# A change to a kernel

A Trainium2 kernel in raw Bass. Each change is traced through the code before it is run; then its result is given, and at the end why.

## The inputs

From the reference program:

~~~python
D_MODEL = 1024
BATCH = 1
SEQ = 256
DEPTH = 2
HEAD_DIM = 64
MIX_WIDTH = D_MODEL
MOBA_HEADS = 6
MLSTM_HEADS = 4
SWA_Q_HEADS = 6
SWA_KV_HEADS = 2
MOBA_WIDTH = MOBA_HEADS * HEAD_DIM
MLSTM_WIDTH = MLSTM_HEADS * HEAD_DIM
SWA_Q_WIDTH = SWA_Q_HEADS * HEAD_DIM
SWA_KV_WIDTH = SWA_KV_HEADS * HEAD_DIM
MOBA_BLOCK = 256
MOBA_TOPK = 3
MOBA_Q_CHUNK = 64
MLSTM_CHUNK = 64
CONV_WIDTH = 4
SWA_WINDOW = 128
ROPE_THETA = 10000.0
D_FF = 4 * D_MODEL
NORM_EPS = 1e-6
IN_SPLITS = (MOBA_WIDTH, MOBA_WIDTH, MOBA_WIDTH, SWA_Q_WIDTH, SWA_KV_WIDTH, SWA_KV_WIDTH, 2 * MLSTM_WIDTH, MLSTM_WIDTH, MLSTM_WIDTH, MLSTM_HEADS, MLSTM_HEADS)
IN_WIDTH = sum(IN_SPLITS)
GRID_W = 64
NA_HEADS = 8
NA_HEAD_DIM = 64
NA_WIN_ROWS = 8
NA_WIN_COLS = 16
NA_QCOL_BLOCK = NA_WIN_COLS
NA_KCOL_BLOCK = 2 * NA_WIN_COLS
SW_HEADS = 8
SW_KV_HEADS = 2
SW_HEAD_DIM = 64
SW_WINDOW = 128
SW_BLOCK = 128
REL_BUCKETS = 32
REL_MAX_DIST = 128
D_FF_2 = 2816
N_BRANCHES = 2
EPS = 1e-6
NEG = -1e30
def setup_inputs(seed=0):
    out = dict(first_inputs(seed))
    for name, value in second_inputs(seed + 1).items():
        if name != "x":
            out[name + "_2"] = value
    return out
def setup_inputs(seed=0):
    import zlib
    import numpy as np
    out = dict(_drawn_inputs(seed))
    spreads = {}
    factors = {'conv_b': 4.1,
     'igate_b': 8.0,
     'mlstm_norm': 4.509,
     'moba_q_norm': 8.0,
     'moba_k_norm': 8.0,
     'swa_q_norm': 8.0,
     'swa_k_norm': 8.0,
     'swa_sinks': 3.648,
     'ffn1_norm_2': 4.041,
     'mix_norm_2': 4.414,
     'b_gate_2': 8.0,
     'na_q_norm_2': 8.0,
     'na_k_norm_2': 8.0,
     'na_rpb_2': 8.0,
     'sw_q_norm_2': 8.0,
     'sw_k_norm_2': 8.0,
     'sw_sink_2': 8.0,
     't5_rel_table_2': 8.0,
     'ffn2_norm_2': 4.126}
    for name, (base, spread) in spreads.items():
        noise = np.random.default_rng([zlib.crc32(name.encode()), seed]).standard_normal(out[name].shape)
        drawn = base * np.exp(spread * noise) if base else spread * noise
        out[name] = __import__('jax').numpy.asarray(drawn.astype(out[name].dtype))
    for name, factor in factors.items():
        out[name] = (out[name] * factor).astype(out[name].dtype)
    return out
~~~

## The kernel

This version passes the check below. Parts that the changes do not touch are left out, as marked.

~~~python
from contextlib import ExitStack
import numpy as np
import concourse.bass as bass
from concourse import mybir
from concourse.alu_op_type import AluOpType as ALU
F32 = mybir.dt.float32
F32R = mybir.dt.float32r
ACT = mybir.ActivationFunctionType
X = mybir.AxisListType.X
P = 128
S = 256
T = S // P
D = 1024
DC = D // P
DEPTH = 2
HD = 64
# ... lines 17 to 21 left out
MOBA, LSTM, SWA, SWA_KV = 6, 4, 6, 2
# ... lines 23 to 29 left out
ZXI, ZXF, ZLQ, ZQK, ZSQ, ZXV, ZXO, ZMV, ZSV = (sum(WIDTH1[m] for m in ORDER1[:ORDER1.index(n)])
                                               for n in ("xi", "xf", "lq", "mq", "sq", "xv", "xo", "mv", "sv"))
QK1 = 2 * MOBA + SWA + SWA_KV
GRID_W = 64
GRID_H = S // GRID_W
NA, SW, SW_KV = 8, 8, 2
# ... lines 36 to 38 left out
BUCKETS, MAX_DIST = 32, 128
# ... lines 40 to 54 left out
RAW, RING = 3, 4
PROBS = 4
GROUP = 512
C_LN1, C_LN2, C_CONV, C_CONVB, C_IB, C_FB, C1 = 0, 8, 16, 32, 36, 37, 38
C2_FFN1, C2_MIX, C2_FFN2, C2_BG, C2_GAIN, C2 = 0, 8, 16, 24, 40, 44
R_GAIN, R_MN, R_SINK, R1 = 0, 256, 512, 518
# ... lines 61 to 69 left out
OUT_HALF = DC // 2
# ... lines 71 to 114 left out
        self.unit = 0
# ... lines 116 to 121 left out
        before = self.release.get(bank)
        self.release[bank] = released_by
        return n, before
    def mark(self, name, n=1):
        self.marks[name] = self.marks.get(name, 0) + n
        return self.marks[name]
    def at(self, name):
        return self.marks.get(name, 0)
def build(nc, a, out):
    ctx = ExitStack()
    with ctx:
        at = [-(-nc.sbuf_base // 64) * 64]
        def sb(name, shape, dt=F32, offset=None):
# ... lines 135 to 157 left out
        t5_tab = sb("t5_tab", [BUCKETS + 1, SW])
# ... lines 159 to 163 left out
        prow1 = sb("prow1", [P, DEPTH, R1])
        prow2 = sb("prow2", [P, DEPTH, SW])
# ... lines 166 to 169 left out
        rstd_h = sb("rstd_h", [P, 64])
# ... lines 171 to 174 left out
        esum = sb("esum", [P, PROBS, T])
        esink = sb("esink", [P, PROBS, T])
        tot = sb("tot", [P, PROBS, T])
        rinv = sb("rinv", [P, PROBS, T])
# ... lines 179 to 185 left out
        def over(name, shape, dt=F32):
# ... lines 187 to 189 left out
        z1 = over("z1", [P, T, IN1])
        qk = over("qk", [P, T, QK1 * HD])
# ... lines 192 to 199 left out
        t5_rel = sb("t5_rel", [SW, REL], offset=o[0])
        lstm_h = over("lstm_h", [P, T, LSTM * HD])
        assert o[0] <= hidden1
        qk_b = [sb("qk_b0", [P, T, 2 * MOBA * HD], offset=hk1_at),
# ... lines 204 to 206 left out
        lstm_q = sb("lstm_q", [P, T, LSTM * HD], offset=xT_at)
# ... lines 208 to 223 left out
        ones = over("ones", [LSTM, S])
        g_row = over("g_row", [LSTM, 2, S])
        g_u = over("g_u", [LSTM, S])
        assert o[0] <= t5_bias0 + 4 * T * SW * S
# ... lines 228 to 242 left out
        probT1 = sb("prob_t1", [P, PROBS, GROUP], offset=scr0 + 4096)
        mixed = [sb(f"mixed{i}", [P, 2, S], offset=scr0 + 2048 * i) for i in range(2)]
        summed = [sb(f"summed{i}", [P, S], offset=scr0 + 4096 + 1024 * i) for i in range(2)]
        prob = [work[:, i * GROUP:(i + 1) * GROUP] for i in range(PROBS)]
        acc = [ctx.enter_context(nc.psum_tensor(f"acc{i}", [P, GROUP], F32)) for i in range(4)]
        sc = [ctx.enter_context(nc.psum_tensor(f"sc{i}", [P, GROUP], F32)) for i in range(2)]
        tp = [ctx.enter_context(nc.psum_tensor(f"tp{i}", [P, GROUP], F32)) for i in range(2)]
        t5_dram = nc.dram_tensor("t5_by_distance", [SW, REL], F32).ap()
        t5_skew = nc.dram_tensor("t5_skew", [P, T, SW, S], F32).ap()
        na_skew = nc.dram_tensor("na_skew", [DEPTH, P, T, NA, S], F32).ap()
        slab_in = [sem(f"slab_in{i}") for i in range(RAW)]
        names = """x_in base_in const_in na_skewed0 na_skewed1 t5_row t5_out t5_turned t5_in bias_in stored
            unit_hi unit_lo units_used act_chain dve_chain
            tp_full0 tp_full1 acc_full0 acc_full1 acc_full2 acc_full3 sc_full0 sc_full1
            x_new a_hi a_lo sq_ready sq_added ms_ready rstd_ready diag_ready rbc_ready
            part_ready sum_ready pre_ready hid_hi hid_lo gate_ready silu_ready gated_ready
            z_act z_dve zg_ready gain_ready
# ... lines 260 to 266 stand in the diff
        acc_full = [s[f"acc_full{i}"] for i in range(4)]
        na_skewed = [s["na_skewed0"], s["na_skewed1"]]
        sc_full = [s["sc_full0"], s["sc_full1"]]
        act_chain, dve_chain = s["act_chain"], s["dve_chain"]
        LAYER1 = dict(z_act=2 * len(G1), qsq_ready=2, qms_ready=3, qrs_ready=3, tables_ready=1, rope_a_ready=2,
                      rope_b_ready=2, rope_sum=2, qk_ready=2, conv_seen=2, gates_seen=1, gate_abs=1, gate_ln=1,
# ... lines 273 to 279 stand in the diff
                      summed_ready=DC, merged_hi=DC, merged_lo=DC, bias_in=16)
        def wait(eng, what):
            if what is not None:
                eng.wait_ge(what[0], what[1])
        def value(b, name, n):
            return s[name], b.at(name) + n
        def tick(eng, b, chain, ins):
            ins.then_inc(chain, 1)
            eng.wait_ge(chain, b.mark("chain"))
# ... lines 289 to 291 left out
        def act_split(act, b, to):
            while b.made < min(to, len(PLAN)):
                u = b.made
                n, j = width_of(u), u // 2
                if u % 2 == 0:
                    act.wait_ge(slab_in[j % RAW], (j // RAW + 1) * 16)
                if u >= RING:
                    act.wait_ge(s["units_used"], u - RING + 1)
                nc.scalar.activation(w_hi[u % RING][:, 0:n], raw[j % RAW][:, (u % 2) * HALF:(u % 2) * HALF + n],
                                     ACT.Copy).then_inc(s["unit_hi"], 1)
                b.made += 1
        def dve_split(dve, b, to):
            while b.made < min(to, len(PLAN)):
                u = b.made
                n, j = width_of(u), u // 2
                dve.wait_ge(s["unit_hi"], u + 1)
                nc.vector.tensor_tensor(w_lo[u % RING][:, 0:n], raw[j % RAW][:, (u % 2) * HALF:(u % 2) * HALF + n],
                                        w_hi[u % RING][:, 0:n].bitcast(F32), ALU.subtract).then_inc(s["unit_lo"], 1)
                b.made += 1
# ... lines 311 to 340 left out
        def act_chunk(act, b, to, gain, n):
            if b.at("x_new"):
                act.wait_ge(s["x_new"], b.at("x_new"))
# ... lines 344 to 360 left out
        def dve_square(dve, b, n):
# ... lines 362 to 367 left out
            nc.vector.tensor_tensor(sumsq[:, :], sumsq[:, :], sq[n % 2][:, :], ALU.add).then_inc(s["sq_added"], 1)
# ... lines 369 to 391 left out
        def dve_ms(dve, b):
            bank, n, _ = rsum_fill(b)
            dve.wait_ge(tp_full[bank], n)
            nc.vector.tensor_scalar(ms2[:, :], tp[bank][:, 0:2 * T].rearrange("p (t i) -> p t i", i=2)[:, :, 0], 1.0 / D,
                                    EPS, ALU.mult, ALU.add).then_inc(s["ms_ready"], 1)
# ... lines 397 to 402 left out
        def dve_diag(dve, b):
            dve.wait_ge(s["rstd_ready"], b.at("rsum"))
            for t in range(T):
                ins = nc.vector.tensor_scalar(diag[:, t, :], ident[:, :], rstd[:, t:t + 1], None, ALU.mult)
            ins.then_inc(s["diag_ready"], 1)
# ... lines 408 to 454 left out
        def dve_sum(dve, b, to, bank=None):
            bank = (b.mark("tile") - 1) % 4 if bank is None else bank
            n = b.mark("part")
            dve.wait_ge(s["part_ready"], n)
            nc.vector.tensor_tensor(to, acc[bank][:, S:2 * S], part[n % 2][:, :], ALU.add).then_inc(s["sum_ready"], 1)
        def dve_x(dve, b, scale, n):
            bank = (b.mark("tile") - 1) % 4
            dve.wait_ge(s["units_used"], b.unit)
            tick(dve, b, dve_chain, nc.vector.scalar_tensor_tensor(
                out=x[:, n, :], in0=acc[bank][:, 0:S], scalar=scale, in1=x[:, n, :], op0=ALU.mult, op1=ALU.add))
            nc.vector.scalar_tensor_tensor(out=x[:, n, :], in0=acc[bank][:, S:2 * S], scalar=scale, in1=x[:, n, :],
                                           op0=ALU.mult, op1=ALU.add).then_inc(s["x_new"], 1)
            b.mark("x_new")
        def dve_x_half(dve, b, n, units):
            bank = (b.mark("tile") - 1) % 4
            dve.wait_ge(s["units_used"], units)
            nc.vector.tensor_tensor(x[:, n, :], acc[bank][:, 0:S], x[:, n, :], ALU.add).then_inc(s["x_new"], 1)
            b.mark("x_new")
        def pe_tile_half(pe, b, src, released_by, need=None):
# ... lines 474 to 476 left out
            for c in range(DC):
                if need is not None:
# ... lines 479 to 481 left out
        def act_down(act, b, n_units, to, gain):
            for n in range(DC):
                b.unit += n_units
                b.mark("tile")
                b.mark("x_new")
                act_split(act, b, b.unit + RING - 1)
                if to is not None:
                    act_chunk(act, b, to, gain, n)
                    act_square(act, b, n)
        def dve_down(dve, b, n_units, scale, to, gain):
            for n in range(DC):
                b.unit += n_units
                dve_split(dve, b, b.unit + RING - 1)
                dve_x(dve, b, scale, n)
                if to is not None:
                    dve_next(dve, b, to, gain, n)
        X1, X2 = OUT_HALF // 2 + OUT_HALF + DC, 3 * DC
        X_DONE = DEPTH * (X1 + X2)
        blk = ctx.enter_context(nc.Block())
        BASE = (("pcol1", pcol1), ("ident", ident), ("neg_half", half), ("ones_m", ones_m))
        CONSTS = ((pcol2, "pcol2"), (onehot, "onehot"), (rope_c, "rope_c"), (rope_s, "rope_s"), (mask_m, "mask_m"),
                  (mask_s, "mask_s"), (pick, "pick"), (mask_n, "mask_n"), (ones, "ones"))
        n_const = len(CONSTS) + 4
        SKEWS = [(l, r) for l in range(DEPTH) for r in range(GRID_H)]
        SKEW_AT = {SLABS * (i + 1) // 24: lr for i, lr in enumerate(SKEWS)}
        @blk.sync
        def _(sp):
            sp.dma_start(x[:, :, :], a["x"]).then_inc(s["x_in"], 16)
            for name, dst in BASE:
# ... lines 511 to 522 stand in the diff
                    t, i = r // 2, r % 2
                    for kr in range(GRID_H):
                        row = (NA_ROWS - 1 - r + kr) * RPB_W + NA_COLS - 1
                        src = bass.AP(a["rpb"].tensor, l * (NA * RPB_H * RPB_W) + row,
                                      [[RPB_H * RPB_W, NA], [-1, GRID_W], [1, GRID_W]])
                        dst = na_skew[l, i * GRID_W:(i + 1) * GRID_W, t, :, kr * GRID_W:(kr + 1) * GRID_W]
# ... lines 529 to 534 stand in the diff
            sp.wait_ge(s["stored"], 16 * DC)
        RSUM1, BCAST1 = 1, 3
        G_K, G_MOBA, G_SWA, G_X, G_V = range(1, len(G1))
        TYPES1 = (((0, MOBA, 0), (MOBA, MOBA, 1)), ((0, SWA, 2), (SWA, SWA_KV, 3)))
        QK_HEADS = ((0, 2 * MOBA), (2 * MOBA, QK1))
        R1_AT = (0, T * 2 * MOBA, T * QK1)
        HALVES1 = (slice(0, P), slice(P, 3 * P))
        HEADS1 = []
        for i in range(LSTM):
            HEADS1.append(dict(lstm=True, q=i // 2, k=2 + i // 2, v=ZXV + i * HD, h=i))
        for i in range(MOBA):
            HEADS1.append(dict(lstm=False, q=i // 2, k=MOBA // 2 + i // 2, v=ZMV + i * HD, sink=None, chunk=i // 2,
                               mask=mask_m, n=i))
        for i, j in enumerate(SWA_ORDER):
            HEADS1.append(dict(lstm=False, q=MOBA + i // 2, k=MOBA + SWA // 2, v=ZSV + (i % 2) * HD, sink=j,
                               chunk=5 + i // 2, mask=mask_s, n=MOBA + i))
        N1 = len(HEADS1)
        SWA_TURN, Y_TURN = LSTM + 2, LSTM + MOBA
        HEADS2 = []
        for i in range(NA):
            HEADS2.append(dict(q=i // 2, k=i // 2, half=i % 2, v=ZVA + i * HD, sink=None, chunk=i // 2, bias=na_bias,
                               h=i))
        for i, j in enumerate(SW_ORDER):
            HEADS2.append(dict(q=4 + i // 2, k=4, half=i % 2, v=ZVS + (i % 2) * HD, sink=j, chunk=4 + i // 2,
# ... lines 559 to 561 left out
        def fills1(b, l):
# ... lines 563 to 571 left out
            for i in range(0, N1, 2):
# ... lines 573 to 580 left out
                if i == Y_TURN:
                    f["y"] = next_tp(b, value(b, "y_lo", 1))
            for i, hd in enumerate(HEADS1):
# ... lines 584 to 586 left out
        def outs1(b):
            f = {}
            _, before = b.fill(("acc", 0), value(b, "lstm_seen", 1))
# ... lines 590 to 612 left out
        def pe_pairs(pe, b, heads, after_scores, beside):
# ... lines 614 to 626 left out
            def turn(i):
                bank, k, before = fills[i]["tp"]
                wait(pe, value(b, "prob_ready", i + 1))
# ... lines 630 to 660 left out
        def dve_heads(dve, b, heads, beside):
# ... lines 662 to 665 left out
            def first(i):
# ... lines 667 to 672 left out
                for t in range(T):
                    start = HIGHEST if hd["sink"] is None else nsink[:, hd["sink"]:hd["sink"] + 1]
                    ins = nc.vector.tensor_tensor_reduce(prob[p][:, tiles[t]], sc[bank][:, tiles[t]],
                                                         hd["bias"][:, t, hd["h"], :], 1.0, start, ALU.add, ALU.min,
                                                         nmx[:, p, t:t + 1])
                ins.then_inc(s["score_seen"], 1)
            def second(i):
                hd, p = heads[i], i % PROBS
                wait(dve, value(b, "exp_done", i + 1))
                soft_scale(dve, b, hd, p, tiles).then_inc(s["prob_ready"], 1)
# ... lines 683 to 700 left out
        def soft_scale(dve, b, hd, p, tiles):
            total = esum
            if hd["sink"] is not None:
                tick(dve, b, dve_chain, nc.vector.tensor_tensor(tot[:, p, :], esum[:, p, :], esink[:, p, :], ALU.add))
                total = tot
            tick(dve, b, dve_chain, nc.vector.reciprocal(rinv[:, p, :], total[:, p, :]))
            for t in range(T):
                ins = nc.vector.tensor_scalar(prob[p][:, tiles[t]], prob[p][:, tiles[t]], rinv[:, p, t:t + 1], None,
                                              ALU.mult)
            return ins
        def soft_exp(hd, p, sinks, tiles):
            if hd["sink"] is not None:
                nc.scalar.activation(esink[:, p, :], nmx[:, p, :], ACT.Exp, bias=sinks[:, hd["sink"]:hd["sink"] + 1])
            for t in range(T):
                ins = nc.scalar.activation(prob[p][:, tiles[t]], prob[p][:, tiles[t]], ACT.Exp, scale=-1.0,
                                           bias=nmx[:, p, t:t + 1], accum_out=esum[:, p, t:t + 1])
            return ins
        def act_heads(act, b, heads, sinks, beside):
# ... lines 719 to 721 left out
            def exps(i):
                wait(act, value(b, "score_seen", i + 1))
                soft_exp(heads[i], i % PROBS, sinks, tiles).then_inc(s["exp_done"], 1)
# ... lines 725 to 745 left out
        def by_head(t):
            return t.rearrange("p t (h d) -> p t h d", d=HD)
# ... lines 748 to 762 left out
        def pe_layer1(pe, b, l):
# ... lines 764 to 814 left out
            def turn(i):
# ... lines 816 to 820 left out
                else:
                    wait(pe, value(b, "prob_ready", hd["n"] + 1))
# ... lines 823 to 857 left out
            for g, (c0, w) in enumerate(G1[:G_V]):
# ... lines 859 to 880 left out
                if g == G_K and l == 0:
                    pe.wait_ge(s["const_in"], 16 * n_const)
# ... lines 883 to 897 left out
            def out_chunk(c):
# ... lines 899 to 902 left out
                if c in (3, 4):
                    wait(pe, value(b, "y_lo", 1))
                else:
                    pe.wait_ge(s["pair_lo"], pair0 + (c + 1 if c < 3 else c - 1))
                for n in range(OUT_HALF):
                    mm = half_block(u, c % 2 * OUT_HALF + n, act_b, c, acc[2 + n // 2][:, n % 2 * S:(n % 2 + 1) * S],
                                    c == 0 and n % 2 == 0, c == DC - 1)
                    if c == DC - 1 and n == 1:
                        mm.then_inc(s["tile_done"], 1)
# ... lines 912 to 914 left out
            for i in range(0, N1, 2):
                turn(i)
                turn(i + 1)
                if i == 0:
                    scores(2)
                    wait(pe, value(b, "qk_ready", 1))
# ... lines 921 to 924 left out
                if i == SWA_TURN:
                    wait(pe, value(b, "qk_ready", 2))
# ... lines 927 to 936 left out
                if i == Y_TURN:
                    wait(pe, value(b, "y_ready", 1))
# ... lines 939 to 966 left out
                bank, before = tile_bank(b, (s["x_new"], b.mark("x_new")))
# ... lines 968 to 975 left out
        def act_layer1(act, b, l, next_gain):
# ... lines 977 to 983 left out
            def squares(k):
                h0, h1 = QK_HEADS[k]
# ... lines 986 to 995 left out
            def decay_exps(m):
                wait(act, value(b, "d_seen", m + 1))
                for t in range(T):
                    ins = nc.scalar.activation(w1[:, m, HALVES1[t]], w1[:, m, HALVES1[t]], ACT.Exp,
                                               bias=gcol[:, t, 0, m:m + 1], scale=-1.0)
                ins.then_inc(s["w_ready"], 1)
            for g, (c0, w) in enumerate(G1[:G_V]):
# ... lines 1003 to 1011 left out
                if g == G_SWA:
# ... lines 1013 to 1018 left out
                    for m in range(LSTM):
                        decay_exps(m)
                        if m == 1:
                            act_split(act, b, b.unit - n + RING + 1)
                if g == G_X:
                    squares(1)
                act_split(act, b, b.unit + RING - 1)
# ... lines 1026 to 1031 left out
            zxo = z1[:, :, ZXO:ZXO + LSTM * HD]
            wait(act, value(b, "z_act", 2 * G_V))
            nc.scalar.activation(zxo, zxo, ACT.Sigmoid).then_inc(s["xo_ready"], 1)
            def copy(i):
                bank, k, _ = f["turn", i]
                act.wait_ge(tp_full[bank], k)
                nc.scalar.copy(probT1[:, i % PROBS, 0:3 * P], tp[bank][:, 0:3 * P]).then_inc(s["probT_ready"], 1)
# ... lines 1039 to 1043 left out
            def exps(i):
                hd = HEADS1[i]
                wait(act, value(b, "score_seen", hd["n"] + 1))
                soft_exp(hd, i % PROBS, prow1[:, l, R_SINK:R_SINK + SWA], HALVES1).then_inc(s["exp_done"], 1)
            def pair(i):
                bank, k, _, _ = out_banks[i]
                act.wait_ge(acc_full[bank], k)
                nc.scalar.activation(act_b[:, HEADS1[i]["chunk"], 0, :], acc[bank][:, 0:S], ACT.Copy)\
# ... lines 1052 to 1054 left out
            for i in range(0, N1, 2):
# ... lines 1056 to 1065 left out
                if i < Y_TURN:
                    act_split(act, b, u0 + RING + i // 2)
                if i == Y_TURN + 2:
                    act_split(act, b, u0 + RING + Y_TURN // 2)
                if i + PROBS < N1:
                    exps(i + PROBS)
                    exps(i + PROBS + 1)
                if i == LSTM:
                    evict(G_V)
                if i == Y_TURN:
                    bank, k, _ = f["y"]
                    act.wait_ge(tp_full[bank], k)
                    nc.scalar.activation(act_b[:, 3:5, 0, :], tp[bank][:, :].rearrange("p (c s) -> p c s", s=S), ACT.Copy)\
                        .then_inc(s["y_hi"], 1)
            act_split(act, b, u0 + RING + Y_TURN // 2 + 1)
            pair(N1 - 2)
# ... lines 1082 to 1099 stand in the diff
                act.wait_ge(s["pre_ready"], k)
                nc.scalar.activation(h[:, 2 * p:2 * p + 2, 0, :], pre[p % 2][:, :, :], ACT.Square)
                if p >= 2:
                    act.wait_ge(s["hid_lo"], k - 2)
                nc.scalar.activation(sqh[p % 2][:, :, :], pre[p % 2][:, :, :], ACT.Square)\
                    .then_inc(s["hid_hi"], 1)
            for n in range(FC1):
                b.unit += 1
                act_split(act, b, b.unit + RING - 1)
# ... lines 1109 to 1119 left out
        def dve_layer1(dve, b, l, next_gain):
            f = {}
            def gates_in():
                bank, k, _ = f["gates"]
                dve.wait_ge(tp_full[bank], k)
                nc.vector.tensor_scalar(g_in[:, :], tp[bank][0:LSTM, 0:S], pcol1[0:LSTM, l, C_IB:C_IB + 1], None,
                                        ALU.add)
                nc.vector.tensor_scalar(g_f[:, :], tp[bank][0:LSTM, S:2 * S], pcol1[0:LSTM, l, C_FB:C_FB + 1], None,
                                        ALU.add).then_inc(s["gates_seen"], 1)
                wait(dve, value(b, "gates_seen", 1))
                nc.vector.scalar_tensor_tensor(out=g_e[:, :], in0=g_f[:, :], scalar=-1.0, in1=g_f[:, :], op0=ALU.mult,
                                               op1=ALU.min).then_inc(s["gate_abs"], 1)
            def gates_sum():
                wait(dve, value(b, "gate_ln", 1))
                tick(dve, b, dve_chain, nc.vector.scalar_tensor_tensor(
                    out=g_f[:, :], in0=g_f[:, :], scalar=0.0, in1=g_e[:, :], op0=ALU.min, op1=ALU.subtract))
                tick(dve, b, dve_chain, nc.vector.tensor_tensor_scan(g_cum[:, :], ones[:, :], g_f[:, :], 0.0,
                                                                     ALU.mult, ALU.add))
                tick(dve, b, dve_chain, nc.vector.tensor_tensor(g_u[:, :], g_in[:, :], g_cum[:, :], ALU.subtract))
                tick(dve, b, dve_chain, nc.vector.tensor_tensor_scan(g_m[:, :], g_u[:, :], g_u[:, :], 0.0,
                                                                     ALU.max, ALU.max))
                nc.vector.tensor_scalar(g_row[:, 0, :], g_m[:, :], -1.0, None, ALU.mult)
                nc.vector.scalar_tensor_tensor(out=g_row[:, 1, :], in0=g_cum[:, :], scalar=-1.0, in1=g_m[:, :],
                                               op0=ALU.mult, op1=ALU.subtract).then_inc(s["gate_rows"], 1)
# ... lines 1144 to 1148 left out
            def decay(m):
                bank, k, _ = f["d", m]
                dve.wait_ge(tp_full[bank], k)
                nc.vector.tensor_tensor(w1[:, m, :], tp[bank][:, 0:3 * P], mask_m[:, :], ALU.add)\
                    .then_inc(s["d_seen"], 1)
            def taps(i):
                wait(dve, value(b, "conv_seen", i + 1))
                for k in range(TAPS):
                    for c in (2 * i, 2 * i + 1):
                        wcol = pcol1[:, l, C_CONV + c * TAPS + TAPS - 1 - k:C_CONV + c * TAPS + TAPS - k]
                        if k == 0:
                            ins = nc.vector.tensor_scalar(cv1[:, c, :], xT[:, c, :], wcol,
                                                          pcol1[:, l, C_CONVB + c:C_CONVB + c + 1], ALU.mult, ALU.add)
                        else:
                            if c % 2 == 0:
                                wait(dve, value(b, "conv_done", i * TAPS + k))
                            ins = nc.vector.scalar_tensor_tensor(out=cv1[:, c, k:S], in0=xT[:, c, 0:S - k], scalar=wcol,
                                                                 in1=cv1[:, c, k:S], op0=ALU.mult, op1=ALU.add)
                    ins.then_inc(s["conv_done"], 1)
            def mean_squares(k):
                wait(dve, value(b, "qsq_ready", k + 1))
                m0, m1 = R1_AT[k], R1_AT[k + 1]
                tick(dve, b, dve_chain, nc.vector.tensor_reduce(ssq[:, m0:m1].rearrange("p (t h) -> p t h", t=T),
                                                                by_head(sq1[k][:, :, :]), X, ALU.add))
                nc.vector.tensor_scalar(msq[:, m0:m1], ssq[:, m0:m1], 1.0 / HD, EPS, ALU.mult, ALU.add)\
                    .then_inc(s["qms_ready"], 1)
            def rope_a(k):
                wait(dve, value(b, "z_act", 2 * (G_SWA + k)))
                wait(dve, value(b, "tables_ready", 1))
                h0, h1 = QK_HEADS[k]
                for hh, nh, y in TYPES1[k]:
                    zz = by_head(z1[:, :, ZQK + h0 * HD:ZQK + h1 * HD])[:, :, hh:hh + nh, :]
                    for t in range(T):
                        ins = nc.vector.tensor_tensor(by_head(qk[:, :, :])[:, t, h0 + hh:h0 + hh + nh, :], zz[:, t],
                                                      rope_gc[:, t, y:y + 1, :].broadcast_to([P, nh, HD]), ALU.mult)
                ins.then_inc(s["rope_a_ready"], 1)
            def rope_sum(k):
                h0, h1 = QK_HEADS[k]
                to = qk[:, :, h0 * HD:h1 * HD]
                wait(dve, value(b, "rope_a_ready", k + 1))
                wait(dve, value(b, "rope_b_ready", k + 1))
                nc.vector.tensor_tensor(to, to, qk_b[k][:, :, :], ALU.add).then_inc(s["rope_sum"], 1)
            def normalise(k):
                h0, h1 = QK_HEADS[k]
                m0, m1 = R1_AT[k], R1_AT[k + 1]
                to = by_head(qk[:, :, h0 * HD:h1 * HD])
                wait(dve, value(b, "rope_sum", k + 1))
                wait(dve, value(b, "qrs_ready", k + 1))
                r = rstd_h[:, m0:m1].rearrange("p (t h) -> p t h", t=T)
                nc.vector.tensor_tensor(to, to, r.unsqueeze(3).broadcast_to([P, T, h1 - h0, HD]), ALU.mult)\
                    .then_inc(s["qk_ready"], 1)
            def lstm_probs(m):
# ... lines 1201 to 1203 left out
                for t in range(T):
                    ins = nc.vector.scalar_tensor_tensor(out=w1[:, m, HALVES1[t]], in0=sc[bank][:, HALVES1[t]],
                                                         scalar=HD ** -0.5, in1=w1[:, m, HALVES1[t]], op0=ALU.mult,
                                                         op1=ALU.mult, accum_out=den[:, t, m:m + 1])
                ins.then_inc(s["lstm_prob"], 1)
            def first(i):
                hd, p = HEADS1[i], i % PROBS
                bank, k, _ = f["sc", i]
                if i >= LSTM + PROBS:
                    tb, tk, _ = f["turn", i - PROBS]
                    dve.wait_ge(tp_full[tb], tk)
                dve.wait_ge(sc_full[bank], k)
                for t in range(T):
                    start = HIGHEST if hd["sink"] is None else nsink[:, hd["sink"]:hd["sink"] + 1]
                    ins = nc.vector.tensor_tensor_reduce(prob[p][:, HALVES1[t]], sc[bank][:, HALVES1[t]],
# ... lines 1219 to 1228 stand in the diff
                c = HEADS1[i]["chunk"]
                nc.vector.tensor_tensor(act_b[:, c, 1, :], acc[bank][:, 0:S], act_b[:, c, 0, :].bitcast(F32),
                                        ALU.subtract).then_inc(s["pair_lo"], 1)
            m0, m1 = R1_AT[2], R1_AT[2] + T * LSTM
            hh = lstm_h[:, :, :].rearrange("p t (h d) -> p (t h) d", d=HD)
            def y_first():
                wait(dve, value(b, "floor_ready", 1))
                wait(dve, value(b, "lstm_prob", LSTM))
                tick(dve, b, dve_chain, nc.vector.scalar_tensor_tensor(out=dabs[:, :, :], in0=den[:, :, :], scalar=-1.0,
                                                                       in1=den[:, :, :], op0=ALU.mult, op1=ALU.max))
                tick(dve, b, dve_chain, nc.vector.tensor_tensor(dabs[:, :, :], dabs[:, :, :], floor[:, :, :], ALU.max))
                tick(dve, b, dve_chain, nc.vector.reciprocal(drec[:, :, :], dabs[:, :, :]))
                bank, k, _ = out_banks["lstm"]
                dve.wait_ge(acc_full[bank], k)
# ... lines 1243 to 1264 stand in the diff
                if g == 0:
                    dve_split(dve, b, b.unit - n + 2 + RING - 1)
                    dve_ms(dve, b)
                    f = fills1(b, l)
                if g == G_K:
                    dve_split(dve, b, b.unit - n + RING)
                    gates_in()
                    taps(0)
                    dve_split(dve, b, b.unit - n + RING + 1)
                    gates_sum()
                if g == G_MOBA and l == 0:
                    dve.wait_ge(sc_full[0], f["t5"][0])
                    nc.vector.tensor_copy(t5_rel[:, :], sc[0][0:SW, :]).then_inc(s["t5_row"], 1)
                if g == G_MOBA:
                    dve_split(dve, b, b.unit - n + RING)
                    taps(1)
                    dve_split(dve, b, b.unit - n + RING + 2)
                    gate_columns()
                    decay(0)
                if g == G_SWA:
                    if l == 0:
                        dve.wait_ge(s["const_in"], 16 * n_const)
                        for i in range(DEPTH):
                            for y in range(4):
                                ins = nc.vector.tensor_scalar(gain2[:, i, y:y + 1],
                                                              pcol2[:, i, C2_GAIN + y:C2_GAIN + y + 1],
                                                              -HD ** -0.5 if y % 2 == 0 else 1.0, None, ALU.mult)
                        ins.then_inc(s["gain_ready"], 1)
                    nc.vector.tensor_scalar(nsink[:, 0:SWA], prow1[:, l, R_SINK:R_SINK + SWA], -1.0, None, ALU.mult)\
# ... lines 1294 to 1296 left out
                    dve_split(dve, b, b.unit - n + RING)
                    decay(3)
                    mean_squares(0)
                    dve_split(dve, b, b.unit - n + RING + 1)
                    rope_a(0)
                if g == G_X:
                    dve_split(dve, b, b.unit - n + RING)
                    rope_sum(0)
                    dve_split(dve, b, b.unit - n + RING + 1)
                    normalise(0)
                    dve_split(dve, b, b.unit - n + RING + 2)
# ... lines 1308 to 1310 left out
                dve_split(dve, b, b.unit + RING - 1)
            out_banks = outs1(b)
            u0 = b.unit
            for i in range(0, N1, 2):
                if i == 0:
                    lstm_probs(2)
                    lstm_probs(3)
                    mean_squares(1)
                if i + PROBS < N1:
# ... lines 1320 to 1340 stand in the diff
                    nc.vector.tensor_tensor(act_b[:, 3:5, 1, :], tp[bank][:, :].rearrange("p (c s) -> p c s", s=S),
                                            act_b[:, 3:5, 0, :].bitcast(F32), ALU.subtract).then_inc(s["y_lo"], 1)
            dve_split(dve, b, u0 + RING + Y_TURN // 2 + 1)
            pair(N1 - 2)
            gain = pcol1[:, l, C_LN2:C_LN2 + DC]
            b.unit = u0 + DC // 2 + OUT_HALF
            dve_split(dve, b, b.unit + RING - 1)
            def next_chunk(n):
                dve_next(dve, b, act_a, gain, n)
            for m in range(OUT_HALF // 2):
                if m == 0:
                    wait(dve, value(b, "tile_done", 1))
                else:
                    dve.wait_ge(s["units_used"], b.unit)
                xs = x[:, 2 * m:2 * m + 2, :].rearrange("p c s -> p (c s)")
                nc.vector.tensor_tensor(xs, acc[2 + m][:, :], xs, ALU.add).then_inc(s["x_new"], 1)
                b.mark("x_new")
                next_chunk(2 * m)
                next_chunk(2 * m + 1)
# ... lines 1360 to 1366 stand in the diff
                next_chunk(n)
            layer_over(b, LAYER1)
            def pre_of(p):
                wait(dve, (s["rbc_ready"], b.at("bcast")))
                dve.wait_ge(s["sum_ready"], part0 + 2 * p + 2)
                nc.vector.scalar_tensor_tensor(out=pre[p % 2][:, :, :], in0=pre[p % 2][:, :, :], scalar=0.0, in1=r_of(2),
                                               op0=ALU.max, op1=ALU.mult).then_inc(s["pre_ready"], 1)
# ... lines 1374 to 1379 left out
            for n in range(FC1):
                b.unit += 1
                dve_split(dve, b, b.unit + RING - 1)
# ... lines 1383 to 1400 left out
        def pool_layer1(pool, b, l):
            pool_norm(pool, b)
            if l == 0:
                pool.wait_ge(s["const_in"], 16 * n_const)
            gain = prow1[:, l, 0:4 * HD].rearrange("p (y d) -> p y d", d=HD)
            for t in range(T):
                nc.gpsimd.tensor_tensor(rope_gc[:, t], rope_c[:, t], gain, ALU.mult)
                for i in range(2):
                    to, frm = slice(i * 32, i * 32 + 32), slice(32 - i * 32, 64 - i * 32)
                    ins = nc.gpsimd.tensor_tensor(rope_gs[:, t, :, to], rope_s[:, t, :, to], gain[:, :, frm], ALU.mult)
            ins.then_inc(s["tables_ready"], 1)
            if l == 0:
# ... lines 1413 to 1415 left out
                for t in range(T):
                    src = bass.AP(t5_dram.tensor, S - 1 - t * P, [[REL, SW], [-1, P], [1, S]])
                    pool.dma_start(t5_skew[:, t, :, :].rearrange("p h k -> h p k"), src).then_inc(s["t5_turned"], 16)
            wait(pool, value(b, "tables_ready", 1))
            def root(k, m0, m1):
                wait(pool, value(b, "qms_ready", k))
                nc.gpsimd.tensor_tensor(rstd_h[:, m0:m1], msq[:, m0:m1], half[:, m0:m1], ALU.pow)\
                    .then_inc(s["qrs_ready"], 1)
            for k in range(2):
# ... lines 1425 to 1427 left out
                h0, h1 = QK_HEADS[k]
                for hh, n, y in TYPES1[k]:
                    zz = by_head(z1[:, :, ZQK + h0 * HD:ZQK + h1 * HD])[:, :, hh:hh + n, :]
                    for t in range(T):
                        for i in range(2):
                            to, frm = slice(i * 32, i * 32 + 32), slice(32 - i * 32, 64 - i * 32)
                            ins = nc.gpsimd.tensor_tensor(by_head(qk_b[k][:, :, :])[:, t, hh:hh + n, to],
                                                          zz[:, t, :, frm],
# ... lines 1436 to 1443 stand in the diff
        TILES2 = [c + i * P for c in (ZQA, ZQS, ZKA) for i in range(4)] + [ZKS]
        GAINS2 = [0, 0, 2, 2, 1, 1, 3]
        FILLS2 = (0, 1, 4, 5, 2, 3, 6)
        ZG_UNITS = 2 * DC
        GATE_STEPS = (0, 1, 2, 3, 4, 6, 7, 8, 9, 11, 12, 13, 14, 15)
        def pe_ffn2(pe, b, src):
# ... lines 1450 to 1458 left out
            for n in range(DC):
                bank, before = tile_bank(b, (s["x_new"], b.mark("x_new")))
# ... lines 1461 to 1468 left out
        def act_ffn2(act, b, to, gain):
# ... lines 1470 to 1478 left out
            for n in range(2 * FC2):
                b.unit += 1
                act_split(act, b, b.unit + RING - 1)
# ... lines 1482 to 1492 left out
        def dve_ffn2(dve, b, to, gain):
            part0 = b.at("part")
            def gate_of(p):
                dve.wait_ge(s["rbc_ready"], b.at("bcast"))
                dve.wait_ge(s["sum_ready"], part0 + 4 * p + 3)
                nc.vector.tensor_tensor(gated[p % 2][:, :, :], gated[p % 2][:, :, :], r_of(2), ALU.mult)\
                    .then_inc(s["gate_ready"], 1)
            def up_of(p):
                dve.wait_ge(s["sum_ready"], part0 + 4 * p + 4)
                tick(dve, b, dve_chain, nc.vector.tensor_tensor(upped[p % 2][:, :, :], upped[p % 2][:, :, :], r_of(2),
# ... lines 1503 to 1536 left out
        def pe_layer2(pe, b):
# ... lines 1538 to 1573 left out
            for m in range(DC // 2):
                for i in range(2):
                    u = pe_unit_in(pe, b)
                    pe.wait_ge(s["pair_lo"], b.at("pair") - (SC if i == 0 else 0))
                    for j in range(DC):
# ... lines 1579 to 1584 left out
                        if i == 1 and j == 3:
                            mm.then_inc(s["tile_done"], 1)
# ... lines 1587 to 1590 left out
                pe_tile_half(pe, b, act_a, (s["x_new"], b.mark("x_new")), merged if n == 0 else None)
# ... lines 1592 to 1594 left out
        def act_layer2(act, b, l, next_gain):
# ... lines 1596 to 1642 left out
            for n in range(DC):
                wait(act, value(b, "zg_ready", n + 1))
                for i in range(2):
                    ins = nc.scalar.activation(g2[:, n, i, :], g2[:, n, i, :], ACT.Sigmoid,
                                               bias=pcol2[:, l, C2_BG + i * DC + n:C2_BG + i * DC + n + 1])
                ins.then_inc(s["g_ready"], 1)
# ... lines 1649 to 1672 left out
        def dve_layer2(dve, b, l, next_gain):
# ... lines 1674 to 1680 left out
            def normalise(k, c, m0, m1):
                wait(dve, value(b, "qrs_ready", k))
                nh = (m1 - m0) // T
                zz = by_head(z2[:, :, c:c + nh * HD])
                r = rstd_h[:, m0:m1].rearrange("p (t h) -> p t h", t=T)
                nc.vector.tensor_tensor(zz, zz, r.unsqueeze(3).broadcast_to([P, T, nh, HD]), ALU.mult)\
                    .then_inc(s["normed"], 1)
            for g, (c0, w) in enumerate(G2):
# ... lines 1689 to 1713 left out
                nc.vector.tensor_scalar(z2[:, 1, c0:c0 + w], acc[group_banks(g)[1]][:, 0:w], rstd[:, 1:2], None,
                                        ALU.mult).then_inc(s["z_dve"], 1)
            part0 = b.at("part")
            def beside(i):
# ... lines 1718 to 1725 left out
                if n % 2:
# ... lines 1727 to 1729 left out
                    nc.vector.tensor_tensor(gg, gg, r_of(2), ALU.mult).then_inc(s["zg_ready"], 1)
# ... lines 1731 to 1734 left out
            for n in range(DC):
                if n % 2 == 0:
                    b.unit += 2
                    dve_split(dve, b, b.unit + RING - 1)
                    wait(dve, value(b, "tile_done", n // 2 + 1))
# ... lines 1740 to 1742 left out
                nc.vector.tensor_tensor(mixed[n % 2][:, :, :], acc[n % 4][:, :].rearrange("p (i s) -> p i s", s=S),
                                        g2[:, n, :, :], ALU.mult).then_inc(s["mixed_ready"], 1)
# ... lines 1745 to 1768 left out
        def pool_layer2(pool, b, l):
            if l == 0:
                pool.wait_ge(s["x_new"], DEPTH * X1 - DC)
# ... lines 1772 to 1779 left out
            for k, m0, m1 in ((1, 0, QKN), (2, QKN, QKN + QKS)):
                wait(pool, value(b, "qms_ready", k))
                nc.gpsimd.tensor_tensor(rstd_h[:, m0:m1], msq[:, m0:m1], half[:, m0:m1], ALU.pow)\
                    .then_inc(s["qrs_ready"], 1)
                if k == 1:
                    wait(pool, value(b, "qrs_ready", 1))
# ... lines 1786 to 1801 left out
        def _(act):
# ... lines 1803 to 1814 left out
            act.wait_ge(s["const_in"], 16 * n_const)
# ... lines 1816 to 1922 left out
~~~

## The check

Each version is built for the chip and then run in the instruction-level simulator with its race detector on. The run must end, and the outputs must be finite and agree with the reference within bounds. A version can fail by a data race, a semaphore race, a deadlock, NaN or inf, wrong values, a read of memory that it has not written, or a refusal by the build. The simulator fills memory that was never written with NaN and refuses most reads of bytes that still belong to an earlier tile. The race detector takes semaphore waits and drains, with what follows from them, as order. Queue order serves between TensorE's matmuls and transposes, except in the row-tile case below; on another engine it does not order a compute instruction's write after an earlier compute instruction's read, whatever the distance. It also counts as data races, when nothing orders them, two engines on one PSUM bank and 32-partition quadrant, reads included; two matmuls from different row tiles of one tiling mode into one bank and quadrant; and two Pool instructions in which different Q7 cores both read or both write the same 16 partitions, the cores being counted from each operand's start partition. A wait on an engine's compute instruction covers its earlier compute instructions. Most reads of SBUF or PSUM bytes last written under another tensor's name are refused, padding included.

## Change 1, to the kernel above

~~~diff
--- before.py
+++ after.py
@@ -260,7 +260,7 @@
             qsq_ready qms_ready qrs_ready tables_ready rope_a_ready rope_b_ready rope_sum qk_ready normed
             conv_seen gates_seen gate_abs gate_ln gate_rows gcol_ready floor_ready conv_done silu_conv xo_ready
             heads_t sink_ready score_seen d_seen w_ready lstm_prob exp_done prob_ready probT_ready pair_hi pair_lo
-            y_hi y_lo
+            y_hi y_lo y_gated y_sq y_unit
             lstm_seen y_ready bias_ready g_ready tile_done mixed_ready summed_ready merged_hi merged_lo""".split()
         s = {n: sem(n) for n in names}
         tp_full = [s["tp_full0"], s["tp_full1"]]
@@ -273,7 +273,7 @@
                       gate_rows=1, gcol_ready=1, floor_ready=1, conv_done=2 * TAPS, silu_conv=1, xo_ready=1, heads_t=5,
                       sink_ready=1, score_seen=MOBA + SWA, d_seen=LSTM, w_ready=LSTM, lstm_prob=LSTM,
                       exp_done=MOBA + SWA, prob_ready=MOBA + SWA, probT_ready=LSTM + MOBA + SWA, lstm_seen=1,
-                      y_ready=1, y_hi=1, y_lo=1, tile_done=1)
+                      y_ready=1, y_hi=1, y_lo=1, y_gated=1, y_sq=1, y_unit=1, tile_done=1)
         LAYER2 = dict(z_act=len(G2), z_dve=len(G2), zg_ready=DC, qsq_ready=2, qms_ready=2, qrs_ready=2, normed=2,
                       heads_t=7, sink_ready=1, score_seen=NA + SW, exp_done=NA + SW, prob_ready=NA + SW,
                       probT_ready=NA + SW, bias_ready=1, g_ready=DC, tile_done=DC // 2, mixed_ready=DC,
@@ -511,12 +511,6 @@
                 sp.dma_start(dst[:], a[name]).then_inc(s["base_in"], 16)
             for j in range(RAW):
                 sp.dma_start(raw[j][:, :], a["slabs"][j]).then_inc(slab_in[j], 16)
-            sp.dma_start(t5_tab[0:BUCKETS, :], a["t5_rel_table_2"]).then_inc(s["const_in"], 16)
-            sp.dma_start(t5_tab[BUCKETS:BUCKETS + 1, :], a["ones"][0:1, 0:SW]).then_inc(s["const_in"], 16)
-            for dst, name in CONSTS:
-                sp.dma_start(dst[:], a[name]).then_inc(s["const_in"], 16)
-            for dst, name in ((prow1, "prow1"), (prow2, "prow2")):
-                sp.dma_start(dst[:], a[name].broadcast_to([P, DEPTH, dst.shape[2]])).then_inc(s["const_in"], 16)
             for j in range(RAW, SLABS):
                 if j in SKEW_AT:
                     l, r = SKEW_AT[j]
@@ -529,6 +523,13 @@
                         sp.dma_start(dst.rearrange("p h k -> h p k"), src).then_inc(na_skewed[l], 16)
                 sp.wait_ge(s["unit_lo"], 2 * (j - RAW) + 2)
                 sp.dma_start(raw[j % RAW][:, :], a["slabs"][j]).then_inc(slab_in[j % RAW], 16)
+                if j == RAW + 1:
+                    sp.dma_start(t5_tab[0:BUCKETS, :], a["t5_rel_table_2"]).then_inc(s["const_in"], 16)
+                    sp.dma_start(t5_tab[BUCKETS:BUCKETS + 1, :], a["ones"][0:1, 0:SW]).then_inc(s["const_in"], 16)
+                    for dst, name in CONSTS:
+                        sp.dma_start(dst[:], a[name]).then_inc(s["const_in"], 16)
+                    for dst, name in ((prow1, "prow1"), (prow2, "prow2")):
+                        sp.dma_start(dst[:], a[name].broadcast_to([P, DEPTH, dst.shape[2]])).then_inc(s["const_in"], 16)
             for n in range(DC):
                 sp.wait_ge(s["x_new"], X_DONE - DC + n + 1)
                 sp.dma_start(out[:, n, :], x[:, n, :]).then_inc(s["stored"], 16)
@@ -1082,18 +1083,14 @@
             gain = pcol1[:, l, C_LN2:C_LN2 + DC]
             b.unit = u0 + DC // 2 + OUT_HALF
             act_split(act, b, b.unit + RING - 1)
-            def new(n):
+            for n in range(DC):
+                if n >= OUT_HALF or n % 2 == 0:
+                    b.mark("x_new")
                 act_chunk(act, b, act_a, gain, n)
+                if n >= OUT_HALF:
+                    b.unit += 1
+                    act_split(act, b, b.unit + RING - 1)
                 act_square(act, b, n)
-            for n in range(0, OUT_HALF, 2):
-                b.mark("x_new")
-                new(n)
-                new(n + 1)
-            for n in range(OUT_HALF, DC):
-                b.unit += 1
-                act_split(act, b, b.unit + RING - 1)
-                b.mark("x_new")
-                new(n)
             layer_over(b, LAYER1)
             def squares_of(p):
                 k = b.mark("hid")
@@ -1219,10 +1216,20 @@
                                                          hd["mask"][:, HALVES1[t]], 1.0, start, ALU.add, ALU.min,
                                                          nmx[:, p, t:t + 1])
                 ins.then_inc(s["score_seen"], 1)
-            def second(i):
-                hd = HEADS1[i]
-                wait(dve, value(b, "exp_done", hd["n"] + 1))
-                soft_scale(dve, b, hd, i % PROBS, HALVES1).then_inc(s["prob_ready"], 1)
+            def seconds(i):
+                hd, p = HEADS1[i], i % PROBS
+                wait(dve, value(b, "exp_done", hd["n"] + 2))
+                total = esum
+                if hd["sink"] is not None:
+                    tick(dve, b, dve_chain, nc.vector.tensor_tensor(tot[:, p:p + 2, :], esum[:, p:p + 2, :],
+                                                                    esink[:, p:p + 2, :], ALU.add))
+                    total = tot
+                tick(dve, b, dve_chain, nc.vector.reciprocal(rinv[:, p:p + 2, :], total[:, p:p + 2, :]))
+                for j in (p, p + 1):
+                    for t in range(T):
+                        ins = nc.vector.tensor_scalar(prob[j][:, HALVES1[t]], prob[j][:, HALVES1[t]],
+                                                      rinv[:, j, t:t + 1], None, ALU.mult)
+                    ins.then_inc(s["prob_ready"], 1)
             def pair(i):
                 bank, _, _, k = out_banks[i]
                 dve.wait_ge(s["pair_hi"], k)
@@ -1243,22 +1250,12 @@
                 nc.vector.tensor_tensor(hh, acc[bank][:, :].rearrange("p (m d) -> p m d", d=HD),
                                         drec[:, :, :].rearrange("p t h -> p (t h)").unsqueeze(2)
                                         .broadcast_to([P, T * LSTM, HD]), ALU.mult).then_inc(s["lstm_seen"], 1)
-                wait(dve, value(b, "lstm_seen", 1))
-                wait(dve, value(b, "xo_ready", 1))
-                tick(dve, b, dve_chain, nc.vector.tensor_tensor(lstm_h[:, :, :], lstm_h[:, :, :],
-                                                                z1[:, :, ZXO:ZXO + LSTM * HD], ALU.mult))
-                tick(dve, b, dve_chain, nc.vector.tensor_tensor(lstm_q[:, :, :], lstm_h[:, :, :], lstm_h[:, :, :],
-                                                                ALU.mult))
+            def y_mean():
+                wait(dve, value(b, "y_sq", 1))
                 tick(dve, b, dve_chain, nc.vector.tensor_reduce(ssq[:, m0:m1].rearrange("p (t h) -> p t h", t=T),
                                                                 by_head(lstm_q[:, :, :]), X, ALU.add))
                 nc.vector.tensor_scalar(msq[:, m0:m1], ssq[:, m0:m1], 1.0 / HD, EPS, ALU.mult, ALU.add)\
                     .then_inc(s["qms_ready"], 1)
-            def y_second():
-                wait(dve, value(b, "qrs_ready", 3))
-                tick(dve, b, dve_chain, nc.vector.tensor_tensor(hh, hh, rstd_h[:, m0:m1].unsqueeze(2)
-                                                                .broadcast_to([P, T * LSTM, HD]), ALU.mult))
-                g = prow1[:, l, R_MN:R_MN + LSTM * HD].unsqueeze(1).broadcast_to([P, T, LSTM * HD])
-                nc.vector.tensor_tensor(lstm_h[:, :, :], lstm_h[:, :, :], g, ALU.mult).then_inc(s["y_ready"], 1)
             for g, (c0, w) in enumerate(G1[:G_V]):
                 n = len(wide_units("", c0, w))
                 b.unit += n
@@ -1320,21 +1317,17 @@
                     first(i + PROBS)
                     first(i + PROBS + 1)
                 if LSTM <= i + 2 < N1:
-                    second(i + 2)
-                    second(i + 3)
+                    seconds(i + 2)
                 if i - 2 >= LSTM:
                     pair(i - 2)
                 if i <= Y_TURN:
                     dve_split(dve, b, u0 + RING - 1 + i // 2)
                 if i == 0:
                     rope_a(1)
-                if i == 2:
-                    rope_sum(1)
-                    normalise(1)
                 if i == LSTM:
                     y_first()
                 if i == LSTM + 2:
-                    y_second()
+                    y_mean()
                 if i == Y_TURN:
                     bank = f["y"][0]
                     wait(dve, value(b, "y_hi", 1))
@@ -1360,7 +1353,7 @@
             for n in range(OUT_HALF, DC):
                 b.unit += 1
                 src = (acc[1], acc[0], sc[0], sc[1])[n - OUT_HALF]
-                dve_split(dve, b, b.unit + RING - 1)
+                dve_split(dve, b, b.unit + RING - 2)
                 dve.wait_ge(s["units_used"], b.unit)
                 nc.vector.tensor_tensor(x[:, n, :], src[:, 0:S], x[:, n, :], ALU.add).then_inc(s["x_new"], 1)
                 b.mark("x_new")
@@ -1436,8 +1429,31 @@
                                                           rope_gs[:, t, y:y + 1, to].broadcast_to([P, n, 32]), ALU.mult)
                 ins.then_inc(s["rope_b_ready"], 1)
                 root(k + 1, R1_AT[k], R1_AT[k + 1])
-            root(3, R1_AT[2], R1_AT[2] + T * LSTM)
+            h0, h1 = QK_HEADS[1]
+            to = qk[:, :, h0 * HD:h1 * HD]
+            wait(pool, value(b, "rope_a_ready", 2))
+            wait(pool, value(b, "rope_b_ready", 2))
+            nc.gpsimd.tensor_tensor(to, to, qk_b[1][:, :, :], ALU.add).then_inc(s["rope_sum"], 1)
+            wait(pool, value(b, "rope_sum", 2))
+            wait(pool, value(b, "qrs_ready", 2))
+            r = rstd_h[:, R1_AT[1]:R1_AT[2]].rearrange("p (t h) -> p t h", t=T)
+            nc.gpsimd.tensor_tensor(by_head(to), by_head(to), r.unsqueeze(3).broadcast_to([P, T, h1 - h0, HD]), ALU.mult)\
+                .then_inc(s["qk_ready"], 1)
+            wait(pool, value(b, "lstm_seen", 1))
+            wait(pool, value(b, "xo_ready", 1))
+            nc.gpsimd.tensor_tensor(lstm_h[:, :, :], lstm_h[:, :, :], z1[:, :, ZXO:ZXO + LSTM * HD], ALU.mult)\
+                .then_inc(s["y_gated"], 1)
+            wait(pool, value(b, "y_gated", 1))
+            nc.gpsimd.tensor_tensor(lstm_q[:, :, :], lstm_h[:, :, :], lstm_h[:, :, :], ALU.mult).then_inc(s["y_sq"], 1)
+            m0, m1 = R1_AT[2], R1_AT[2] + T * LSTM
+            root(3, m0, m1)
             wait(pool, value(b, "qrs_ready", 3))
+            hh = lstm_h[:, :, :].rearrange("p t (h d) -> p (t h) d", d=HD)
+            nc.gpsimd.tensor_tensor(hh, hh, rstd_h[:, m0:m1].unsqueeze(2).broadcast_to([P, T * LSTM, HD]), ALU.mult)\
+                .then_inc(s["y_unit"], 1)
+            wait(pool, value(b, "y_unit", 1))
+            g = prow1[:, l, R_MN:R_MN + LSTM * HD].unsqueeze(1).broadcast_to([P, T, LSTM * HD])
+            nc.gpsimd.tensor_tensor(lstm_h[:, :, :], lstm_h[:, :, :], g, ALU.mult).then_inc(s["y_ready"], 1)
             pool_norm(pool, b)
             layer_over(b, LAYER1)
         QKN, QKS = T * 2 * NA, T * (SW + SW_KV)
~~~

### Trace

1. Hunks in order.
 - `names`: three new semaphores, y_gated, y_sq, y_unit.
 - `LAYER1`: each gets an advance of 1 per layer.
 - SP: the 13 constant loads move from before the slab loop to after the slab `j == RAW + 1`, that is j=4.
 - ACT output phase: one loop over n=0..7, with the split between `act_chunk` and `act_square` for n>=4.
 - DVE: `second` becomes `seconds` on pairs of `esum`, `tot`, `rinv`.
 - DVE: `y_first` is cut and `y_mean` added; `y_second` is removed.
 - DVE loop: `rope_sum(1)` and `normalise(1)` are removed.
 - DVE output phase: the split target is lowered by one.
 - Pool: takes over the second rope sum and normalisation and four products on `lstm_h`/`lstm_q`.

2. Constants, count. `n_const = len(CONSTS) + 4` is 9+4=13. The moved block issues 2 + 9 + 2 = 13 DMAs of 16. Waiters ask for 208, the full total, so no partial DMA count is used as completion. The count closes.

3. Constants, deadlock? SP at j=3 waits `unit_lo` >= 2; at j=4 it waits for 2*(4-3)+2 = 4. Units 0..3 use slabs 0 and 1, both loaded before the loop. `act_split` asks `units_used` only for u >= RING = 4, and `dve_split` needs only `unit_hi`. DVE at g=0 splits to `b.unit - n + 2 + RING - 1`, past 4, before its own const wait at G_SWA. PE waits only at `g == G_K`, so group 0 and its units run first. Even DVE's unit 4 needs only one used unit. These waits cannot hold SP.

4. ACT's own `act.wait_ge(s["const_in"], 16 * n_const)` stands at block level, after omitted lines. Were it ahead of ACT's fourth split, SP could not pass j=4. The lines that place it are left out, so no fault can be claimed there; it remains a risk.

5. Constants, reads. `ones` is read in `gates_sum` and `mask_m` in `decay(0)` before DVE's const wait. Both come after a PE transpose: `gates_in` waits `tp_full[bank]`, and `decay` does too. PE's const wait is printed at G_K; the fill itself is in omitted lines. All waits still require the full 208, so moving the producer does not weaken any such chain. Pool reads `prow1` after its own const wait.

6. ACT output loop. Old marks of x_new: before n=0, 2, 4, 5, 6, 7, so six. New condition `n >= OUT_HALF or n % 2 == 0` gives the same six. Let U = u0+8. ACT has made U+3 units before it. At n=4 ACT waits for x_new; DVE has `b.unit` = U+1 and splits to U+1+2 = U+3, already made, then waits `units_used` >= U+1. PE needs unit index U, which is made. DVE adds, x_new rises, ACT does the chunk and then makes index U+3, which needs `units_used` >= U. No cycle.

7. Middle and last trip. At n=5 DVE splits to U+4, which ACT made in trip n=4 after its chunk. At n=7 DVE splits to U+6, ACT made U+6 at n=6; PE needs index U+3, made. ACT ends at U+7; the following FC1 loop on DVE asks U+5+3 = U+8, as ACT's does. With the old DVE target of U+4 at n=4 there would have been a cycle with ACT's new order; the `RING - 2` removes it. `act_square` after the split waits on no units. Closed.

8. `seconds`: indices. Calls have even i=4..14, so p is 0 or 2 and p+1 at most 3. MOBA heads are 4..9 and SWA 10..15, so no pair mixes sinks. `exp_done` is `n + 2`: for i=4 it is 2, for i=14 it is 12, the last. ACT issues `exps(i + PROBS)` and the next one together, with no wait on prob_ready between. `prob_ready` is incremented inside the j loop, two per pair, 12 in all. PE's `hd["n"] + 1` is met.

9. `seconds`: are rewrites of `rinv` and `tot` ordered after reads four heads earlier? `seconds(8)` writes rinv[0:2], read by `seconds(4)`. `first(8)` waits `tp_full` of turn(4), which waits prob_ready 1; `first(9)` waits turn(5), prob_ready 2. Those precede exp_done 6. Ordered. ACT's new `esum` waits score_seen, issued behind those DVE reads. The add to the reciprocal, and the reciprocal to the scaling, are ticked.

10. Pool rope sum. It waits rope_a_ready 2 (DVE's writes of `qk`) and rope_b_ready 2 (its own `qk_b[1]`). It then waits rope_sum 2 and qrs_ready 2 before the in-place product. The Trainium skill's GPSIMD page warns that consecutive Pool instructions are no barrier between cores; these waits supply one, and every operand begins at partition 0. All operands are SBUF, so Pool's lack of PSUM access is not touched.

11. Semaphore race on qk_ready and rope_sum? Each now has increments from DVE (k=0) and Pool (k=1). PE waits qk_ready 1. Pool's increment follows rope_a_ready 2, from `rope_a(1)`, which DVE issues after `normalise(0)`; a wait on that instruction covers the earlier ones. So the first increment is always DVE's. In the next layer DVE's third follows PE's wait for 2 through the layer's data. Closed.

12. Pool's mLSTM products. The PSUM read stays on DVE in `y_first`, ending in lstm_seen. Pool waits lstm_seen and xo_ready, writes `lstm_h`, waits y_gated, writes `lstm_q`, increments y_sq. `lstm_q` lies on `xT`; the DVE taps that read xT precede lstm_seen on DVE. `y_mean` waits y_sq, so it reads bytes written under the name `lstm_q`.

13. Does Pool's later write of `lstm_h` follow its own read in the square? `root(3)` waits qms_ready 3, from `y_mean`, which waited y_sq. Then qrs_ready 3 precedes the `rstd_h` product, and y_unit the gain product. PE waits y_ready 1 at Y_TURN. Next-layer writers of `rstd_h` or `lstm_q` come behind y_ready or qms_ready. `lstm_q` lives one DVE trip longer; other tenants of that address are partly left out.

14. Deadlock across engines. Pool needs `mean_squares(1)` and `rope_a(1)`, both at DVE i=0; PE needs qk_ready 2 at i=6. `y_first` runs at DVE i=4, `y_mean` at i=6, and y_ready is needed at i=10. Up to `y_ready`, Pool has no wait on anything later than these. DVE's removed waits on rope_sum and qrs_ready only fed the removed operations. The three LAYER1 advances match one increment each.

15. Weighing: no printed line yields a fault. The riskiest new access is Pool's in-place `lstm_h` product after the square, closed by `wait(dve, value(b, "y_sq", 1))` through qms_ready 3. The residual risk is the position of ACT's const wait. The forecast is a pass.

Verdict before the run: it passes the check (chance of passing: 77 in 100).

### Result

The version failed with a data race.

~~~text
RaceCondition: Single-core race (core 0)
READ(ones_122) without proper synchronization with prior op WRITE(ones_122) that updates const_in to 176, but this READ only waited on const_in >= 0. The prior op is SDMA packets on HWDGE queue of SP (qSPDynamicHW) engines 0,1,2,3 (#20 on engine 0).
Prior Instruction I-168 :  SP DMACopy out=[dt.float32@ones_122_set:[[256, 4], [1, 256]]] in=[dt.float32@in_ones_set:[[256, 4], [1, 256]]] queue=qSPDynamicHW mode=Copy oob_is_err=True cce_op=AluOpType.bypass single_packet=False ant_dge_precooked=True  update:S[const_in]+=16
Current Instruction I-15485 : DVE TensorScalarPtr wait:S[dve_chain]>=1 out=[dt.float32@gate2_100_set:[[256, 4], [1, 256]]] in=[dt.float32@ones_122_set:[[256, 4], [1, 256]], 0, dt.float32@gate1_99_set:[[256, 4], [1, 256]]] op0=AluOpType.mult reverse0=False op1=AluOpType.add reverse1=False apply_transpose=False is_tensor_scalar_addr=False is_scalar_tensor_tensor=True is_tensor_tensor_scan=True negate_second_output=False  update:S[dve_chain]++1
~~~

## Trying a fix

The DVE instruction in the message is the first `tensor_tensor_scan` of `gates_sum`, which reads `ones`. The message says that the prior write of `ones` raises `const_in` to 176, while this read waited only on `const_in` >= 0. 176 is the eleventh of the 13 increments of 16: two for `t5_tab`, then the nine of `CONSTS`, with `ones` last. `gates_sum()` runs at `g == G_K`, but DVE's own wait for 16 * 13 = 208 stands two groups later, at G_SWA. Step 5 took the chain through PE for cover; PE's const wait likely stands behind the gate fill. What set the race off is the move of the loads behind slab 4: before, they were issued ahead of slab 3, whose completion likely covered them. A repair can put a full-count wait on DVE before the scan. Placed before `gates_sum()`, it also covers `mask_m` in `decay(0)` at G_MOBA, the same slip, and leaves the loads where the change put them.

~~~diff
--- before.py
+++ after.py
@@ -1269,4 +1269,6 @@
                     taps(0)
                     dve_split(dve, b, b.unit - n + RING + 1)
+                    if l == 0:
+                        dve.wait_ge(s["const_in"], 16 * n_const)
                     gates_sum()
                 if g == G_MOBA and l == 0:
~~~

The scan and everything later on DVE now follow all 13 loads, `mask_m` included. The new wait should not deadlock: SP needs `unit_lo` >= 4 to issue the loads, and DVE has split past unit 4 at g=0. PE already asks for 208 at G_K. The risk left is a second fault that this race hid, in the left-out reads of constants or in Pool's new products, whose buffers share space with others. A pass is more likely than not. Chance of passing: 77 in 100.

The patched version passed the check.

The run confirms that a full-count wait before `gates_sum()` cures the race; the patched version was not run on a chip. The loads keep their new place. What is given up is that layer 0's gate scans may start before all 13 loads land. The older wait at `G_SWA` now asks nothing new and could go. The try guessed, each with "likely", at where PE's wait stands and at what slab 3's completion covered. The race message bears out the first: `gates_in` waits for PE's gate fill, so a PE wait for 208 ahead of that fill would have ordered the scan. No run proves the second.

The try also called `mask_m` in `decay(0)` "the same slip", which no run shows. Before `decay(0)` in layer 0, DVE waits on `sc_full[0]` for the `t5` fill and then on `tp_full` for the decay fill. Either fill may stand behind PE's wait for 208, which would cover `mask_m`, but the fills are in left-out lines.

## Why change 1 failed

A read of bytes written by a DMA that SP issued, as here, needs a wait that covers that DMA. The Trainium skill's DMA page makes the full completion count the ordering that a kernel has, so on a chip the scan could multiply by stale bytes.

The passing kernel had no wait on `const_in` before the scan either. DVE's splits before the scan likely required a slab issued behind the constants, and by the same page its increment lands after every earlier write of its SDMA engine.

The trace in hindsight. Step 5 went wrong: "All waits still require the full 208, so moving the producer does not weaken any such chain." It conceded that the fill's position was not printed, and closed anyway. A transpose orders `ones` only if PE's constant wait, or another wait that covers the load, precedes it.

The printed code showed `gates_sum()` called at `G_K` and DVE's wait under `G_SWA`. Step 2 counted the increments correctly but checked only the printed waiters, not the readers without a wait.

Step 15 therefore ranked the wrong access as riskiest; the `lstm_h` chain drew no complaint, and the patched version passes with it. The worry in step 4 about ACT's wait is not a deadlock in the patched version's run, which ends. The unit arithmetic of steps 6 and 7 holds.

To carry over. When DMA loads move later in a queue, list every reader of each loaded tensor and find the wait on the load's semaphore that orders it, on its own engine or on another whose work it waits for. A reader without one may have been covered only by a later DMA's semaphore, and the move takes that cover away.
